# A change to a kernel

A Trainium2 kernel in raw Bass. Each change is traced through the code before it is run; then its result is given, and at the end why.

## The inputs

From the reference program:

~~~python
D_MODEL = 1024
BATCH = 1
SEQ = 1024
DEPTH = 1
DEC_BATCH = 8
DEC_SEQ = 4
PAST_LEN = 4096
PAGE_SIZE = 128
HEAD_DIM = 64
ATT_HEADS = 8
ATT_KV_HEADS = 2
ATT_REP = ATT_HEADS // ATT_KV_HEADS
CMP_BLOCK = 32
CMP_STRIDE = 16
CMP_HIDDEN = 64
SEL_BLOCK = 64
SEL_TOPN = 16
WINDOW = 512
SEL_Q_BLOCK = 64
WIN_Q_BLOCK = 128
N_BUCKETS = 32
MAX_DISTANCE = 128
SSD_HEADS = 8
SSD_HEAD_DIM = 64
SSD_GROUPS = 2
SSD_REP = SSD_HEADS // SSD_GROUPS
SSD_STATE = 64
SSD_CONV = 4
SSD_CHUNK = 128
D_ATT = ATT_HEADS * HEAD_DIM
D_SSD = SSD_HEADS * SSD_HEAD_DIM
D_MIX = D_ATT + D_SSD
D_KV = ATT_KV_HEADS * HEAD_DIM
D_CONV = D_SSD + 2 * SSD_GROUPS * SSD_STATE
D_FF = ((8 * D_MODEL // 3 + 255) // 256) * 256
OFF_KV = D_ATT
OFF_GATE = OFF_KV + 6 * D_KV
OFF_Z = OFF_GATE + 3 * ATT_HEADS
OFF_XBC = OFF_Z + D_SSD
OFF_DT = OFF_XBC + D_CONV
D_IN = OFF_DT + SSD_HEADS
RMS_EPS = 1e-6
SEL_FORCE = 1e30
kernel_name = 'hymba_nsa_ssd_step'
~~~

The reference program's inputs, by name, type and shape:

~~~text
x_prompt: float32 [1, 1024, 1024]
x_sample: float32 [8, 4, 1024]
cache_k_cmp: float32 [1, 320, 128, 2, 64]
cache_v_cmp: float32 [1, 320, 128, 2, 64]
cache_k_sel: float32 [1, 320, 128, 2, 64]
cache_v_sel: float32 [1, 320, 128, 2, 64]
cache_k_win: float32 [1, 8, 512, 2, 64]
cache_v_win: float32 [1, 8, 512, 2, 64]
state_conv: float32 [1, 8, 3, 768]
state_ssm: float32 [1, 8, 8, 64, 64]
page_table: int32 [8, 32]
norm_mix: float32 [1, 1024]
w_in: float32 [1, 1024, 2592]
q_norm: float32 [1, 64]
k_norm: float32 [1, 64]
cmp_pe: float32 [1, 2, 32, 64]
cmp_w1: float32 [1, 2, 32, 64, 64]
cmp_w2: float32 [1, 2, 64, 64]
rel_bias: float32 [32, 8]
conv_w: float32 [1, 4, 768]
conv_b: float32 [1, 768]
dt_bias: float32 [1, 8]
a_log: float32 [1, 8]
d_skip: float32 [1, 8]
ssd_norm: float32 [1, 512]
w_out: float32 [1, 1024, 1024]
norm_ffn: float32 [1, 1024]
w_gate: float32 [1, 1024, 2816]
w_up: float32 [1, 1024, 2816]
w_down: float32 [1, 2816, 1024]
~~~

## The kernel

This version passes the check below. Parts that the changes do not touch are left out, as marked.

~~~python
import math
from collections import deque, namedtuple
from contextlib import ExitStack, contextmanager
import numpy as np
import concourse.bass as bass
from concourse import mybir
from concourse.alu_op_type import AluOpType as ALU
ACT = mybir.ActivationFunctionType
AX = mybir.AxisListType
F32 = mybir.dt.float32
U32 = mybir.dt.uint32
I32 = mybir.dt.int32
P = 128
DM, SEQ, DB, DS, PAST, PAGE = 1024, 1024, 8, 4, 4096, 128
HD, NH, NG, REP = 64, 8, 2, 4
# ... lines 16 to 30 left out
TOK = SEQ + NS
# ... lines 32 to 145 left out
def stage_project(nc, io, m):
# ... lines 147 to 161 left out
    tokens = lambda p: slice(p * PIECE, (p + 1) * PIECE)
# ... lines 163 to 225 left out
    dt_parts = [(slice(0, P), slice(0, NT)), (slice(0, NS), slice(NT, NT + 1))]
# ... lines 227 to 242 left out
    with stage(nc, "x_loaded*3 raw_landed*3 first_landed*3 w_first w_hi w_ready x_root x_scaled x_turned u_whole u_hi u_ready projected taken_a "
                   "taken_v squared summed rooted turned_back copied_back stored*2 stored_v kept consts_in rest_in gains_in gains_turned gains_ready warmed pages_in "
                   "filled bias_mm bias_row bias_stored page_float page_row padded tapped conv_done silu_done "
# ... lines 246 to 279 left out
        with nc.Block() as block:
# ... lines 281 to 386 left out
            def _(pe):
# ... lines 388 to 411 left out
                def head_sums(i):
                    x_ = norms.index(i)
                    pe.wait_ge(s.squared, x_ + 1)
# ... lines 415 to 440 left out
                def compress(kv):
# ... lines 442 to 449 left out
                    for t in range(CSTRIDE):
                        for g in range(NG):
                            rows_ = slice(64 * g, 64 * g + 64)
# ... lines 453 to 527 left out
            def _(act):
# ... lines 529 to 535 left out
                def u_hi(j):
                    for h in range(2):
                        act.wait_ge(s.u_whole, 2 * j + h + 1)
                        nc.scalar.activation(u[:, HI, 4 * h:4 * h + 4, j * P:j * P + rows[j]],
                                             ut_of(j)[:, 4 * h:4 * h + 4, 0:rows[j]], ACT.Copy).then_inc(s.u_hi, 1)
                def w_hi(b, half):
# ... lines 542 to 547 left out
                    nc.scalar.activation(wp[:, b % W_RING, HI, 4 * half:4 * half + 4, 0:width],
                                         raw_of(q)[:, :, 0:width], ACT.Copy).then_inc(s.w_hi, 1)
                def take_conv(i):
# ... lines 551 to 556 left out
                    if p < 2:
                        nc.scalar.activation(ev[:, slot_of[b], lo:lo + PIECE], bank[:, 0:PIECE], ACT.Copy).then_inc(s.taken_a, 1)
                        return
                    nc.scalar.activation(ev[:, slot_of[b], lo:lo + PROMPT_END], bank[:, 0:PROMPT_END], ACT.Copy)
                    nc.scalar.activation(raws[:, b, :, 3:3 + DS], bank[:, PROMPT_END:PIECE].rearrange(
                        "p (b t) -> p b t", b=DB), ACT.Copy).then_inc(s.taken_a, 1)
                    taken(act, i)
                    if b == 0:
                        act.wait_ge(s.state_taken, 1)
                        act.wait_ge(s.padded, 1)
                        act.wait_ge(m.params_in, 16 * N_PARAMS)
                    nc.scalar.activation(m.xc[:, b, 0:SEQ], ev[:, slot_of[b], 0:SEQ], ACT.Identity,
                                         bias=m.convb[:, b:b + 1], scale=m.convw[:, 0, b:b + 1])
                    nc.scalar.activation(m.xc[:, b, SEQ:TOK].rearrange("p (b t) -> p b t", b=DB), raws[:, b, :, 0:DS],
                                         ACT.Identity, bias=m.convb[:, b:b + 1],
                                         scale=m.convw[:, 0, b:b + 1]).then_inc(s.tapped, 1)
                def shift(kv):
                    act.wait_ge(s.cmp_summed, kv + 1)
                    for g in range(NG):
                        y = nc.scalar.activation(up[:, kv, g, :], (SUMS, SIDE)[g][CHID:P, kv * P:kv * P + N_CMP + 2], ACT.Copy)
# ... lines 577 to 589 left out
                def square(i):
# ... lines 591 to 594 left out
                    nc.scalar.activation(sq[:, x_ % 2, :], m.bank[i % 4][:, 0:PIECE], ACT.Square).then_inc(s.squared, 1)
                def keys_hi(b):
# ... lines 597 to 600 left out
                    nc.scalar.activation(m.kd[0:64, br, 0, :], src[0:64, :], ACT.Copy, scale=-1.0)
                    nc.scalar.activation(m.kd[64:P, br, 1, :], src[64:P, :], ACT.Copy, scale=-1.0).then_inc(s.keys_hi, 1)
                    nc.scalar.activation(m.kd[0:64, br, 1, :], src[64:P, :], ACT.Copy, scale=-1.0).then_inc(s.keys_split, 1)
# ... lines 604 to 609 left out
                def copy_back(b, i):
# ... lines 611 to 621 left out
                    elif kind[b] == SMALL:
                        src = bank[0:r, 0:t * 32].rearrange("p (t c) -> p t c", t=t)
                        nc.scalar.activation(m.gates[0:r, lo:hi, :], src[:, :, 0:3 * NH], ACT.Sigmoid)
                        y = nc.scalar.activation(m.dt[0:r, lo:hi, 0:8], src[:, :, 3 * NH:32], ACT.Copy)
                    elif which in (3, 5):
                        act.wait_ge(s.tail_turned, 2)
                        y = nc.scalar.activation(m.v[0:r, lo:hi, 0 if which == 3 else 1, :], src, ACT.Copy)
                    else:
# ... lines 630 to 633 left out
                        y = nc.scalar.activation(kout[0:r, q % 2, 0:t * P], bank[0:r, 0:t * P], ACT.Copy)
# ... lines 635 to 661 left out
                for i, (b, p) in enumerate(items):
# ... lines 663 to 691 left out
                    if SOFTPLUS + 2 <= i < SOFTPLUS + 8:
                        b2 = i - SOFTPLUS - 2
                        act.wait_ge(s.conv_done, 2 * (b2 + 1))
                        nc.scalar.activation(m.xc[:, b2, :], m.xc[:, b2, :], ACT.Silu).then_inc(s.silu_done, 1)
                roots(N - 1)
            @block.gpsimd
            def _(pool):
# ... lines 699 to 719 left out
                y.then_inc(s.padded, 1)
# ... lines 721 to 727 left out
            def _(dve):
# ... lines 729 to 744 left out
                def u_lo(j):
                    r = slice(j * P, j * P + rows[j])
# ... lines 747 to 755 left out
                def taps(b):
                    dve.wait_ge(s.tapped, b + 1)
                    slot = ev[:, slot_of[b], :]
                    small = m.xc[:, b, SEQ:TOK].rearrange("p (b t) -> p b t", b=DB)
                    for k in range(1, 4):
                        y = nc.vector.scalar_tensor_tensor(m.xc[:, b, 0:SEQ], slot[:, k:k + SEQ], m.convw[:, k, b:b + 1],
                                                           m.xc[:, b, 0:SEQ], ALU.mult, ALU.add)
# ... lines 763 to 789 left out
                def add_halves(kv):
                    dve.wait_ge(s.shifted, kv + 1)
                    if kv == 0:
                        dve.wait_ge(s.padded, 1)
                    for rows_ in (slice(0, CHID), slice(CHID, P)):
# ... lines 795 to 925 left out
                            nc.vector.tensor_copy(tail_rows[:, lo * P:hi * P], SIDE[0:27, 0:(hi - lo) * P]
                                                  ).then_inc(s.tail_taken, 1)
                    for kv in range(2):
                        if i == step(kv, 4):
                            put_pe(kv)
                        if i == step(kv, 7):
                            take_compressed(kv)
                            if kv == 1:
                                nc.vector.tensor_copy(st[:, 0:2], st[:, 0:2]).then_inc(s.kc_stats, 1)
                    if kind[b] in (ROWS, ZGATE, SMALL):
                        take(i)
                    for kv in range(2):
                        if i == step(kv, 5):
                            add_halves(kv)
                    if i == SOFTPLUS:
                        low_steps()
                    if i == SOFTPLUS + 2:
                        steps()
                    if b == FIRST_NORM and p == 1:
                        norm_kc()
                    if i == KC_TURN + 1:
                        take_kc()
                    for b2 in backs:
                        if kind[b2] == NORM and i == back_at[b2] + 3:
                            keys_lo(b2)
                    if i - 1 in norms:
                        normed(i - 1)
                normed(N - 1)
def place_compression(nc, m):
    sb = Region(nc, m.work_end, m.mix_start)
    w = m.cmp = Buffers()
    w.w1 = sb("cmp_w1", [P, 2, 8, 2, CHID])
    return w
def by_head_pair(ap):
    return ap.rearrange("o b (i h) p n -> (h p) (o b) i n", h=2)
# ... lines 961 to 967 stand in the diff
    xe = sb("x_to_end", [P, 2, DSSD])
    xes = sb("x_to_end_s", [NS, DSSD])
    bt = sb("b_tok", [P, 2, P])
    cpad = sb("c_by_group", [P, NG, TOK])
    cm = sb("c_of_b", [P, NG, DB, NS])
    bm = sb("b_of_b", [NS, DB, P])
    states = sb("states", [P, NT + 1, 256])
    s0 = sb("state0", [P, DB, 256])
    diag = sb("dskip_diag", [P, 4, P])
    db = sb("dta_of_b", [NS, DB, 8])
    sums = sb("dta_sums", [P, 3, NT, 8])
    ex = sb("decays", [P, 3, NT, 8])
    sums_s = sb("dta_sums_s", [NS, 3, 8])
    ex_s = sb("decays_s", [NS, 3, 8])
    sums_b = sb("dta_sums_b", [P, DB, 8])
    ex_b = sb("decays_b", [P, DB, 8])
    dec = sb("decay_of_chunk", [P, NT, 4])
    dec_b = sb("decay_of_b", [P, DB, 4])
    n = NT + 1
    ysum = m.ysum
    junk = sb("junk_y", [P, 256])
    AC, TOT, DIFF = 0, 1, 2
    XT, SIDE, SEG0, TURN, Y, YO, ST = 0, 1, 2, 4, 5, 6, 7
    rows = [NS] + [P] * NT
    cols = [slice(SEQ, TOK)] + [slice(j * P, (j + 1) * P) for j in range(NT)]
    tile = [NT] + list(range(NT))
    xin = lambda i, k: m.xc[:, k, cols[i]]
    by_head = lambda ap: ap.rearrange("p (h d) -> p h d", h=8)
    per_head = lambda ap, r: ap.unsqueeze(2).broadcast_to([r, 8, HD])
    out = lambda i: m.mix[0:rows[i], tile[i], DATT:DM]
    decay = lambda i, kind: ex_s[:, kind, :] if i == 0 else ex[:, kind, i - 1, :]
    tri = lambda i: c("s_tri")[0:NS, 0:NS] if i == 0 else c("tri")
    strict_p = sb("strict", [P, P])
    strict_s = sb("strict_s", [NS, NS])
    strict = lambda i: strict_s[:, :] if i == 0 else strict_p[:, :]
    hd = by_head_pair
    chunks = sample_chunks()
    w = place_compression(nc, m)
    with stage(nc, "cmp_loaded padded zeroed db_ready sums_ready sums_taken ex_ready s0_turned s0_taken cm_ready cpad_ready diag_ready bm_ready "
                   "td_ready xt_ready seg_ready e_ready side_ready bt_ready m_ready xdt_ready xe_ready st_ready state_ready "
                   "yo_ready yo_taken y_ready y_taken gated squared sb_ready sb_added turned_out out_taken "
                   "act_c dve_c") as s:
        with nc.Block() as block:
            @block.tensor
            def _(pe):
                def sums_of_dta():
                    bank = m.bank[SIDE]
                    nc.tensor.matmul(bank[:, 0:64], c("tri"), m.dt[:, 0:NT, 8:16], start=True, stop=True)
                    nc.tensor.matmul(bank[:, 64:128], c("ones"), m.dt[:, 0:NT, 8:16], start=True, stop=True)
                    nc.tensor.matmul(bank[0:NS, 128:136], tri(0), m.dt[0:NS, NT, 8:16], start=True, stop=True)
                    nc.tensor.matmul(bank[0:NS, 136:144], c("s_ones")[0:NS, 0:NS], m.dt[0:NS, NT, 8:16], start=True, stop=True)
                    pe.wait_ge(s.db_ready, 1)
                    nc.tensor.matmul(bank[:, 144:208], c("ones")[0:NS, :], db[:, :, :], start=True,
                                     stop=True).then_inc(s.sums_ready, 1)
                def turn_states():
                    for b in range(DB):
                        for i in range(2):
                            t = nc.tensor.transpose(m.bank[4 + b // 2][:, (b % 2) * 256 + i * P:(b % 2) * 256 + (i + 1) * P],
                                                    m.hin[:, b, i, :, :], c("ident"))
                        if b % 2 == 1:
                            t.then_inc(s.s0_turned, 1)
                def front(i):
                    r = rows[i]
                    if i >= 1:
                        pe.wait_ge(s.xdt_ready, i)
                    for k in range(4):
                        x = nc.tensor.transpose(m.bank[XT][0:r, k * P:(k + 1) * P], xin(i, k), c("ident"))
                    x.then_inc(s.xt_ready, 1)
                    pe.wait_ge(s.td_ready, i + 1)
                    for h in range(2):
                        if i >= 1:
                            pe.wait_ge(s.e_ready, 2 * (i - 1) + h + 1)
                        nc.tensor.matmul(m.bank[SEG0 + h][0:r, 0:4 * r], strict(i), td[0:r, i % 2, 4 * h:4 * h + 4, 0:r],
                                         start=True, stop=True).then_inc(s.seg_ready, 1)
                    if i >= 1:
                        pe.wait_ge(s.m_ready, i)
# ... lines 1044 to 1049 stand in the diff
                                             start=True, stop=True)
                    x.then_inc(s.side_ready, 1)
                def back(i):
                    r, j = rows[i], i - 1
                    if i >= 1:
                        pe.wait_ge(s.bt_ready, i + 1)
                        pe.wait_ge(s.xe_ready, i + 1)
                        if i >= 2:
                            pe.wait_ge(s.state_ready, j)
                        if i >= 2:
                            pe.wait_ge(s.sb_added, i - 1)
                        else:
                            pe.wait_ge(s.s0_taken, 4)
                        for g in range(NG):
                            x = nc.tensor.matmul(m.bank[ST][64 * g:64 * g + 64, 0:256], bt[0:r, i % 2, 64 * g:64 * g + 64],
                                                 xe[0:r, i % 2, 256 * g:256 * (g + 1)], start=True, stop=True)
                        x.then_inc(s.st_ready, 1)
                        sample_state(i - 1)
                        pe.wait_ge(s.yo_taken, i)
                        for g in range(NG):
                            x = nc.tensor.matmul(m.bank[YO][0:r, 256 * g:256 * (g + 1)], cpad[:, g, cols[i]], states[:, j, :],
                                                 start=True, stop=True)
                        x.then_inc(s.yo_ready, 1)
                    else:
                        pe.wait_ge(s.cm_ready, 1)
                        pe.wait_ge(s.s0_taken, 4)
                        for g in range(NG):
                            for b in range(DB):
                                x = nc.tensor.matmul(m.bank[YO][0:r, 256 * g:256 * (g + 1)], cm[:, g, b, :], s0[:, b, :],
                                                     start=(b == 0), stop=(b == DB - 1))
                        x.then_inc(s.yo_ready, 1)
                    pe.wait_ge(s.m_ready, i + 1)
                    if i >= 1:
                        pe.wait_ge(s.y_taken, i)
                    else:
                        pe.wait_ge(s.diag_ready, 1)
# ... lines 1086 to 1090 left out
                    x.then_inc(s.y_ready, 1)
                def sample_state(b):
# ... lines 1093 to 1096 left out
                        x = nc.tensor.matmul(m.bank[ST][64 * g:64 * g + 64, 256:512], bm[:, b, 64 * g:64 * g + 64],
                                             xes[:, 256 * g:256 * (g + 1)], start=True, stop=True)
                    x.then_inc(s.sb_ready, 1)
                def turn_out(b):
                    if b < DB:
                        pe.wait_ge(s.sb_added, b + 1)
                    else:
                        pe.wait_ge(s.state_ready, NT)
                    if b >= 1:
                        pe.wait_ge(s.out_taken, b)
                    for i in range(2):
                        src = s0[:, b, i * P:(i + 1) * P] if b < DB else states[:, NT, i * P:(i + 1) * P]
                        x = nc.tensor.transpose(m.bank[TURN][:, i * P:(i + 1) * P], src, c("ident"))
                    x.then_inc(s.turned_out, 1)
                sums_of_dta()
                pe.wait_ge(m.ssm_loaded, 64)
                turn_states()
                for i in range(n + 1):
                    if i < n:
                        front(i)
                    if i >= 3:
                        turn_out(i - 3)
                    if i >= 1:
                        back(i - 1)
                turn_out(DB - 1)
                turn_out(DB)
            @block.scalar
            def _(act):
                chain = Chain(act, s.act_c)
                def exps(i):
                    r = rows[i]
                    if i >= 2:
                        act.wait_ge(s.y_ready, i - 1)
                    for h in range(2):
                        act.wait_ge(s.seg_ready, 2 * i + h + 1)
                        nc.scalar.activation(seg[0:r, i % 2, 4 * h:4 * h + 4, 0:r],
                                             m.bank[SEG0 + h][0:r, 0:4 * r].rearrange("p (h l) -> p h l", h=4),
                                             ACT.Exp).then_inc(s.e_ready, 1)
                def square(i):
                    act.wait_ge(s.gated, i + 1)
                    for g in range(NG):
                        x = nc.scalar.activation(junk[0:rows[i], :], out(i)[:, 256 * g:256 * (g + 1)], ACT.Square,
                                                 accum_out=ysum[0:rows[i], 0, i, g:g + 1])
                        chain(x)
                def take_out(b):
# ... lines 1142 to 1147 stand in the diff
                nc.scalar.activation(ex_b[:, :, :], sums_b[:, :, :], ACT.Exp).then_inc(s.ex_ready, 1)
                act.wait_ge(s.zeroed, 1)
                for i in range(n + 1):
                    if i < n:
                        exps(i)
                    if i >= 3:
                        take_out(i - 3)
# ... lines 1155 to 1162 stand in the diff
                    r = rows[i]
                    if i >= 2:
                        pool.wait_ge(s.seg_ready, 2 * (i - 1))
                    nc.gpsimd.tensor_tensor(td[0:r, i % 2, :, 0:r], tri(i).unsqueeze(1).broadcast_to([r, 8, r]),
                                            m.dt[0:r, tile[i], 8:16].unsqueeze(2).broadcast_to([r, 8, r]),
                                            ALU.mult).then_inc(s.td_ready, 1)
                def to_end(i):
                    r = rows[i]
                    pool.wait_ge(s.xdt_ready, i + 1)
                    if i >= 3:
                        pool.wait_ge(s.st_ready, i - 2)
                    dst = xes[:, :] if i == 0 else xe[:, i % 2, :]
                    nc.gpsimd.tensor_tensor(by_head(dst), by_head(xdt[0:r, i % 2, :]), per_head(decay(i, DIFF), r),
                                            ALU.mult).then_inc(s.xe_ready, 1)
                def gate(i):
# ... lines 1178 to 1184 stand in the diff
                nc.gpsimd.memset(states[:, 0, :], 0.0).then_inc(s.zeroed, 1)
                steps(1)
                pool.wait_ge(s.ex_ready, 1)
                for i in range(n + 1):
                    if i < n:
# ... lines 1190 to 1196 stand in the diff
            @block.vector
            def _(dve):
                chain = Chain(dve, s.dve_c)
                def prologue():
                    nc.vector.tensor_tensor(strict_s[:, :], c("s_ones")[0:NS, 0:NS], tri(0), ALU.subtract)
                    nc.vector.tensor_tensor(strict_p[:, :], c("ones"), c("tri"), ALU.subtract)
# ... lines 1203 to 1213 stand in the diff
                    chain(nc.vector.tensor_copy(sums_s[:, 0:2, :].rearrange("p a h -> p (a h)"), bank[0:NS, 128:144]))
                    nc.vector.tensor_copy(sums_b[:, :, :].rearrange("p b h -> p (b h)"), bank[:, 144:208])
                    nc.vector.tensor_tensor(sums[:, DIFF, :, :], sums[:, TOT, :, :], sums[:, AC, :, :], ALU.subtract)
                    nc.vector.tensor_tensor(sums_s[:, DIFF, :], sums_s[:, TOT, :], sums_s[:, AC, :],
                                            ALU.subtract).then_inc(s.sums_taken, 1)
                    dve.wait_ge(s.zeroed, 1)
                    for g in range(NG):
                        h = slice(64 * g, 64 * g + 64)
                        flat = cm[h, g, :, :]
                        i = nc.vector.tensor_copy(bass.AP(flat.tensor, flat.offset, [flat.ap[0], [NS + DS, DB], [1, DS]]),
                                                  m.xc[h, 5, SEQ:TOK].rearrange("p (b t) -> p b t", b=DB))
                    i.then_inc(s.cm_ready, 1)
                    nc.vector.tensor_tensor(
                        diag[:, :, :].rearrange("p k (h d) -> p k h d", h=2),
                        c("ident").rearrange("p (h d) -> p h d", h=2).unsqueeze(1).broadcast_to([P, 4, 2, HD]),
                        m.dskip[:, :].rearrange("p (k h) -> p k h", k=4).unsqueeze(3).broadcast_to([P, 4, 2, HD]),
                        ALU.mult).then_inc(s.diag_ready, 1)
                def start_states():
                    for k in range(4):
                        dve.wait_ge(s.s0_turned, k + 1)
                        nc.vector.tensor_copy(s0[:, 2 * k:2 * k + 2, :].rearrange("p b x -> p (b x)"),
                                              m.bank[4 + k][:, :]).then_inc(s.s0_taken, 1)
                def decays():
                    dve.wait_ge(s.ex_ready, 1)
                    for g in range(NG):
                        h = slice(64 * g, 64 * g + 64)
                        nc.vector.tensor_copy(dec[h, :, :], ex[h, TOT, :, 4 * g:4 * g + 4])
                        i = nc.vector.tensor_copy(dec_b[h, :, :], ex_b[h, :, 4 * g:4 * g + 4])
                    chain(i)
                def front(i):
                    r = rows[i]
                    dve.wait_ge(s.xt_ready, i + 1)
                    if i >= 2:
                        dve.wait_ge(s.y_ready, i - 1)
                        dve.wait_ge(s.xe_ready, i - 1)
                    nc.vector.tensor_tensor(by_head(xdt[0:r, i % 2, :]), by_head(m.bank[XT][0:r, :]),
                                            per_head(m.dt[0:r, tile[i], 0:8], r), ALU.mult).then_inc(s.xdt_ready, 1)
                    if i == 0:
                        start_states()
                    dve.wait_ge(s.side_ready, i + 1)
                    cb = m.bank[SIDE][0:r, P:P + 2 * r].rearrange("p (g l) -> p g l", g=NG)
                    nc.vector.tensor_copy(bt[0:r, i % 2, :], m.bank[SIDE][0:r, 0:P]).then_inc(s.bt_ready, 1)
                    chain(nc.vector.tensor_tensor(cb, cb, tri(i).unsqueeze(1).broadcast_to([r, NG, r]), ALU.mult))
                    if i == 0:
                        dve.wait_ge(s.bt_ready, 1)
                        nc.vector.tensor_tensor(bm[:, :, :], bt[0:NS, 0, :].unsqueeze(1).broadcast_to([NS, DB, P]),
                                                c("s_of_b")[0:NS, :].unsqueeze(2).broadcast_to([NS, DB, P]),
                                                ALU.mult).then_inc(s.bm_ready, 1)
                    for g in range(NG):
                        dve.wait_ge(s.e_ready, 2 * i + g + 1)
                        x = nc.vector.tensor_tensor(seg[0:r, i % 2, 4 * g:4 * g + 4, 0:r], seg[0:r, i % 2, 4 * g:4 * g + 4, 0:r],
                                                    cb[:, g, :].unsqueeze(1).broadcast_to([r, 4, r]), ALU.mult)
                    x.then_inc(s.m_ready, 1)
                def back(i):
                    r, j = rows[i], i - 1
                    if i >= 1:
                        dve.wait_ge(s.sb_ready, i)
                        if j >= 1:
                            dve.wait_ge(s.state_ready, j)
                        for k in range(REP):
                            x = nc.vector.scalar_tensor_tensor(states[:, j + 1, HD * k:HD * (k + 1)],
                                                               states[:, j, HD * k:HD * (k + 1)], dec[:, j, k:k + 1],
                                                               m.bank[ST][:, HD * k:HD * (k + 1)], ALU.mult, ALU.add)
                        x.then_inc(s.state_ready, 1)
                        b = j
                        for k in range(REP):
                            x = nc.vector.scalar_tensor_tensor(s0[:, b, HD * k:HD * (k + 1)], s0[:, b, HD * k:HD * (k + 1)],
                                                               dec_b[:, b, k:k + 1],
                                                               m.bank[ST][:, 256 + HD * k:256 + HD * (k + 1)], ALU.mult, ALU.add)
                        x.then_inc(s.sb_added, 1)
                    dve.wait_ge(s.yo_ready, i + 1)
                    nc.vector.tensor_tensor(by_head(out(i)), by_head(m.bank[YO][0:r, :]), per_head(decay(i, AC), r),
                                            ALU.mult).then_inc(s.yo_taken, 1)
# ... lines 1287 to 1292 stand in the diff
                        front(i)
                    if i == 0:
                        decays()
                    if i >= 1:
                        back(i - 1)
            @block.sync
            def _(sp):
                for kv in range(2):
                    for j in range(2):
                        src = io.cmp_w1[0, kv, 16 * j:16 * (j + 1), :, :].rearrange("(q s) d h -> (s d) q h", s=2)
                        sp.dma_start(w.w1[:, kv, :, j, :], src).then_inc(s.cmp_loaded, 16)
                for b in range(0, DB, 2):
                    sp.wait_ge(s.out_taken, b + 2)
# ... lines 1306 to 1314 stand in the diff
CW = CSTRIDE * DKV
def stage_prompt_attention(nc, io, m):
    c = m.c
    assert SEQ // SELB <= 16
    sb = Region(nc, m.prompt_att_start, m.work_end)
    BEHIND, RING_P, CC = 2, 3, 640
    psel = sb("p_sel", [P, RING_P, 2, SEQ])
    pwc = sb("p_win_cmp", [P, RING_P, 2, CC + P])
    SLOTS_P = 10
    pt = Region(nc, m.work_end, m.mix_start)("p_T", [P, 4, 2, 2, P])
    qs = sb("q_parts", [P, Q_UNITS, 2, 2, P], F32R)
    U = NT * NG * 2
    negmax = sb("neg_max", [P, U, 2, 3])
    sums = sb("row_sums", [P, U, 2, 3])
    scale = sb("row_scale", [P, U, 2, 3])
    qd, units = m.qd, UNITS
    CMP, SEL, WINB = 0, 1, 2
    win_tiles = lambda t: min(t, 4) + 1
    cmp_keys = lambda t: 8 * t + 7
    keys_of = lambda t, branch: (t + 1) * P if branch == 0 else win_tiles(t) * P
    def pt_slot(F):
        x = F % SLOTS_P
        if x < 4:
            return pt[:, x, :, :, :]
        if x >= 8:
            return m.mix[:, NT, 512 * (x - 8):512 * (x - 7)].rearrange("p (k r q) -> p k r q", k=2, r=2)
        return m.mix[:, 2 * (x - 4):2 * (x - 4) + 2, 3 * 256:DM].rearrange("p k (r q) -> p k r q", r=2)
    def tiles(u):
        t = units[u][0]
        return ([(SEL, k, k * P, P) for k in range(t + 1)] +
                [(WINB, t + 1 - win_tiles(t) + k, k * P, P) for k in range(win_tiles(t))] + [(CMP, 0, CC, P)])
    def fills(u):
        x = tiles(u)
        return [x[i:i + 2] for i in range(0, len(x), 2)]
    first_fill = [0]
    for u in range(U):
# ... lines 1351 to 1375 left out
    with stage(nc, "gates_out gates_in tables q_loaded*2 q_split zeroed cleared table_in*2 scored prepared exp_done rated scaled turned copied_v copied_a weighted o_taken dve_c pool_c") as s:
        def copied(engine, F):
            engine.wait_ge(s.copied_a if by_act[F] else s.copied_v, copies_before[F])
        with nc.Block() as block:
            @block.sync
            def _(sp):
# ... lines 1382 to 1394 left out
                for u in range(Q_RAW, U):
# ... lines 1396 to 1404 left out
                    if u == 14:
                        for i in range(4):
                            sp.dma_start(m.hin[:, :, i % 2, i // 2, :], by_head_pair(io.state_ssm)[:, :, i, :]
# ... lines 1408 to 1468 left out
            def copy(engine, v, f):
# ... lines 1470 to 1476 left out
                x = nc.scalar.activation(to, have, ACT.Copy) if by_act[F] else nc.vector.tensor_copy(to, have)
# ... lines 1478 to 1540 left out
            def _(dve):
# ... lines 1542 to 1574 left out
                def rate(u, part):
                    dve.wait_ge(s.exp_done, 4 * u + 2 * part + 2)
                    brs = slice(SEL, SEL + 1) if part == 0 else slice(CMP, WINB + 1, WINB - CMP)
# ... lines 1578 to 1639 left out
def sample_attention(nc, io, m, w):
# ... lines 1641 to 1659 left out
    copies_before = [sum(1 for x in ACT_FILLS[:f + 1] if x == ACT_FILLS[f]) for f in range(n_fills)]
    with stage(nc, "zeroed q_placed turned copied_v copied_a used grouped w2_in win_k_in win_v_in shifted added hidden_done projected "
                   "taken squared k_sums k_rstd k_normed c_scored c_ready c_exp c_weights imp_done masked "
                   "raw_taken s_taken s_ready s_exp w_taken w_ready w_exp "
                   "o_ready dve_c act_c") as s:
        def copied(engine, f):
            engine.wait_ge(s.copied_a if ACT_FILLS[f] else s.copied_v, copies_before[f])
        def used(engine, *fill):
            engine.wait_ge(s.used, at[fill] + 1)
        def chunk_here(engine, chunk):
            n = chunk_at[chunk]
            engine.wait_ge(m.ring_landed[n % RING], 16 * (n // RING + 1))
        def ring(chunk):
            return ring_slot(m, chunk_at[chunk])
        with nc.Block() as block:
            @block.sync
            def _(sp):
                vs = io.s_v_sel.rearrange("o b t g d -> t (o b) (g d)")
                vw = io.vw_new.rearrange("(b t) c -> t b c", b=DB)
                window = lambda src, hb: src.rearrange("o b (p k) g d -> p (o b) (k g d)", k=4)[:, hb * B4:(hb + 1) * B4, :]
                def load_values(hb):
                    bs = slice(hb * B4, (hb + 1) * B4)
                    sp.dma_start(w.wv[:, :, :], window(io.cache_v_win, hb)).then_inc(s.win_v_in, 16)
                    sp.dma_start(w.vn[:, :, 0, :], vs[:, bs, :]).then_inc(s.win_v_in, 16)
                    sp.dma_start(w.vn[:, :, 1, :], vw[:, bs, :]).then_inc(s.win_v_in, 16)
                def store(hb):
                    sp.wait_ge(s.o_ready, hb + 1)
                    sp.dma_start(m.os_dram[hb, :, :], w.os[:, hb, :]).then_inc(m.o_stored, 16)
                def load_w_out():
                    sp.wait_ge(s.turned, at["comp", 15, 7] + 1)
                    for k in range(W_OUT_EARLY):
                        sp.dma_start(m.w_out_raw[:, k, :], io.w_out[0, k * P:(k + 1) * P, :]).then_inc(m.w_out_in[k], 16)
                sp.wait_ge(s.zeroed, 1)
                for kv in range(2):
                    for g in range(NG):
                        sp.dma_start(w.w2[64 * g:64 * g + 64, kv, g * HD:(g + 1) * HD], io.cmp_w2[0, kv, :, :]
# ... lines 1696 to 1701 stand in the diff
                load_values(1)
                store(0)
                load_w_out()
                store(1)
                sp.wait_ge(m.ssd_stored, SSD_STORES)
            @block.gpsimd
            def _(pool):
                nc.gpsimd.memset(w.w2[:, :, :], 0.0)
                nc.gpsimd.memset(w.hid[:, 255:256], 0.0)
                nc.gpsimd.memset(w.pc[:, 255:256], 0.0)
                nc.gpsimd.memset(w.imp[:, 0:257:256], 0.0)
                nc.gpsimd.memset(w.score[:, SCORES - 1:SCORES], 2e30)
                nc.gpsimd.memset(w.q[:, :, :, :], 0.0).then_inc(s.zeroed, 1)
                for n, chunk in list(enumerate(chunks))[EARLY:]:
                    if n >= RING:
                        kind, hb, h, sh = chunks[n - RING][:4]
                        if kind == "comp":
                            pool.wait_ge(s.grouped, 4 * hb + 2 * h + sh + 1)
                        elif kind == "keys":
                            pool.wait_ge(s.turned, at["keys", hb, 4 * h + 2 * sh + 1, chunks[n - RING][4]] + 1)
                        else:
                            used(pool, "weights", hb, 4 * h + 2 * sh + 1)
                    gather(nc, io, m, n, chunk)
            @block.tensor
            def _(pe):
                def turn(f):
                    if f >= n_fills:
                        return
                    if f >= 3:
                        copied(pe, f - 3)
                    kind, hb, i = order[f][:3]
                    if kind == "comp":
                        u, q = hb, i
                        G = 2 * u + q // 4
                        pe.wait_ge(s.grouped, 2 * G + 2)
# ... lines 1737 to 1873 left out
            def copy(engine, f):
# ... lines 1875 to 1883 left out
                for to, src in parts:
                    if ACT_FILLS[f]:
                        x = nc.scalar.activation(to, src, ACT.Copy)
# ... lines 1887 to 1892 left out
            def _(act):
                chain = Chain(act, s.act_c)
                def shift(u):
# ... lines 1896 to 1898 left out
                    nc.scalar.activation(w.up[0:CHID, :], m.bank[u % 2][CHID:P, 0:256], ACT.Copy).then_inc(s.shifted, 1)
                    nc.scalar.activation(w.up[CHID:P, :], m.bank[u % 2][0:CHID, 256:512], ACT.Copy).then_inc(s.shifted, 1)
# ... lines 1901 to 1909 left out
                def ssd_scale(j, g):
                    r, tile = (NS, NT) if j == 0 else (P, j - 1)
                    part = m.mix[0:r, tile, DATT + 256 * g:DATT + 256 * (g + 1)]
                    nc.scalar.activation(part, part, ACT.Copy, scale=ysum[0:r, 2, j, g:g + 1])
                def squares(hb):
# ... lines 1915 to 1917 left out
                    nc.scalar.activation(w.kcT[:, :], w.kraw[:, hb, :], ACT.Square).then_inc(s.squared, 1)
# ... lines 1919 to 1928 left out
                def raw_scores(hb, j):
                    used(act, "keys", hb, j, 3)
                    if hb == 0 and j == 0:
                        act.wait_ge(m.ssd_stored, SSD_STORES)
                    if hb:
                        weights_turned(act, 7)
                    nc.scalar.activation(w.ss[:, DS + j * 512:DS + (j + 1) * 512], m.bank[(j + 1) % 2][:, :],
                                         ACT.Copy).then_inc(s.raw_taken, 1)
# ... lines 1937 to 1971 left out
            def _(dve):
# ... lines 1973 to 1982 left out
                def place_queries():
                    dve.wait_ge(s.zeroed, 1)
                    for g in range(NG):
                        rows = slice(64 * g, 64 * g + 64)
# ... lines 1987 to 2003 left out
                def key_sums(hb):
                    dve.wait_ge(s.squared, hb + 1)
# ... lines 2006 to 2054 left out
                def take_scores(hb, j):
                    used(dve, "keys", hb, j, 3)
                    if hb == 0 and j == 4:
                        dve.wait_ge(m.ssd_stored, SSD_STORES)
# ... lines 2059 to 2149 left out
    sb = Region(nc, m.sample_end, m.work_end - RING * HW_ * 4)
# ... lines 2151 to 2179 left out
def stage_finish_mixer(nc, io, m):
# ... lines 2181 to 2203 left out
    with stage(nc, "o_loaded x_loaded*3 w_hi w_split w_split_pool turned mT_hi mT_ready mixed h_ready h_stored h_normed "
                   "h_turned u_whole u_sum u_hi u_split h_root h_rstd act_c h_early") as s:
        with nc.Block() as block:
# ... lines 2207 to 2235 left out
            def _(act):
                chain = Chain(act, s.act_c)
                def mix_hi(j, halves=range(2)):
                    for h in halves:
# ... lines 2240 to 2243 left out
                        nc.scalar.activation(mT[:, j % 2, HI, 4 * h:4 * h + 4, 0:rows[j]], mixed_T(j, h),
                                             ACT.Copy).then_inc(s.mT_hi, 1)
# ... lines 2246 to 2251 left out
                for k in range(KT):
# ... lines 2253 to 2256 left out
                    nc.scalar.activation(wo[:, HI, k, :], raw[:, k, :], ACT.Copy, scale=gain).then_inc(s.w_hi, 1)
                for j in range(n + 1):
                    if j + 1 < n:
                        mix_hi(j + 1)
                    if j >= 1:
                        i = j - 1
                        statistics(i)
                        for p in {5: range(7)}.get(i, ()):
                            act.wait_ge(s.u_sum, 5)
                            x_hi = m.u[0, PRODUCTS[p], HI]
                            nc.scalar.activation(x_hi[:, :, :], m.u_whole[0, PRODUCTS[p]][:, :, :], ACT.Copy).then_inc(s.u_hi, 1)
                        for p in {NT - 2: range(len(FIRST))}.get(i, ()):
                            act.wait_ge(m.first_sum, sum(q in W_SUMS for q in FIRST[:p + 1]))
                            nc.scalar.activation(m.first_wp[p][:, HI, :, :], first_weights(m, p), ACT.Copy).then_inc(m.first_hi, 1)
# ... lines 2271 to 2327 left out
            def _(pool):
# ... lines 2329 to 2338 left out
                early_sum(EARLY_POOL[0], slice(0, QUARTER))
                pool.wait_ge(s.u_whole, 2 * NT)
                pool.wait_ge(m.early_sum, 1)
                early_sum(EARLY_POOL[1], slice(0, EARLY_COLS))
            @block.vector
            def _(dve):
# ... lines 2345 to 2350 left out
                def early_sum(i):
                    _, a, b, op = next(u for u in U_SUMS if u[0] == i)
                    cols = slice(0, EARLY_COLS)
# ... lines 2354 to 2478 left out
def stage_ffn(nc, io, m):
# ... lines 2480 to 2521 left out
    with stage(nc, "landed*2 w_sum w_hi w_split u_sum u_hi u_split m_done copied c_done silu_done g_ready "
# ... lines 2523 to 2525 left out
        with nc.Block() as block:
            @block.sync
            def _(sp):
# ... lines 2529 to 2531 left out
                def block_of(t, i):
                    b = g_block(i, t[1])
                    return slice(b, b + 1) if t[0] is None else bass.ds(t[0] + b, 1)
                def to_block(t, i, src):
                    return sp.dma_start(m.g_dram[:, block_of(t, i), :], src.unsqueeze(1))
                def store_rest(t, tg):
                    f = slice(2 * t[1], 2 * t[1] + 2) if t[0] is None else bass.ds(t[0] * 2 + 2 * t[1], 2)
# ... lines 2539 to 2555 left out
                def turn(t, more):
                    if more:
                        following = slice(t[1] + 1, t[1] + 2) if t[0] is None else bass.ds(t[0] + t[1] + 1, 1)
# ... lines 2559 to 2571 left out
                load(slice(0, 1), 1)
# ... lines 2573 to 2575 left out
            def _(act):
                def hi(t, side, p):
# ... lines 2578 to 2590 left out
                    nc.scalar.activation(wp[side, p][:, HI, :, :], src, ACT.Copy).then_inc(s.w_hi, 1)
                def copy(t, side, tg, i):
# ... lines 2593 to 2595 left out
                    nc.scalar.activation((s5 if i == 5 else s2)[:, :], bank(tg, i), ACT.Copy).then_inc(s.copied, 1)
# ... lines 2597 to 2599 left out
                def u_hi(p):
# ... lines 2601 to 2603 left out
                    nc.scalar.activation(m.u[1, i, HI][:, :, :], m.u_whole[1, i][:, :, :], ACT.Copy).then_inc(s.u_hi, 1)
# ... lines 2605 to 2674 left out
            def _(dve):
# ... lines 2676 to 2694 left out
                def u_sum(i):
                    _, a, b, op = next(u for u in U_SUMS if u[0] == i)
                    cols = slice(EARLY_COLS, QUARTER) if i in (*EARLY_POOL, *EARLY_DVE) else slice(0, QUARTER)
# ... lines 2698 to 2820 left out
def rest_rows(k):
    return slice(2 * QUARTER * k + NC, 2 * QUARTER * (k + 1))
# ... lines 2823 to 2866 left out
def down_sync(sp, s, d):
    def store(a, c, q):
        r, cols = 2 * QUARTER * a + P * q, slice(c * NC, (c + 1) * NC)
# ... lines 2870 to 2899 left out
def down_w_hi(nc, act, s, d, w):
# ... lines 2901 to 2907 left out
    nc.scalar.activation(d.w_hi[w % W_SLOTS][:, :], src, ACT.Copy).then_inc(s.wd_hi, 1)
def down_g_hi(nc, act, s, d, j):
    act.wait_ge(s.g_in[j % G_SLOTS], 16 * (j // G_SLOTS + 1))
    nc.scalar.activation(d.g_hi[j % G_SLOTS][:, :], d.g_x[j % G_SLOTS][:, :], ACT.Copy).then_inc(s.gd_hi, 1)
def down_scalar(nc, act, s, d):
    def rest_copy(c):
# ... lines 2914 to 2916 left out
        nc.scalar.activation(d.rest_low[0:NS, :], d.bank[D_REST_BANKS[c]][NS:2 * NS, :], ACT.Copy).then_inc(s.rest_low, 1)
    for j in range(2, D_STEPS):
        if j == D_EARLY:
            act.wait_ge(s.m_done, 28 * PAIRS)
        if j == 9:
            act.wait_ge(s.rest_in, 16)
            nc.scalar.activation(d.rest[:, :, 0:NS], d.rest_x[:, :, :], ACT.Copy).then_inc(s.rest_hi, 1)
# ... lines 2924 to 3034 left out
class Memory:
    def __init__(self, nc):
# ... lines 3037 to 3040 left out
        sb = Region(nc, start, end)
# ... lines 3042 to 3074 left out
        self.xc = sb("conv_out", [P, 6, TOK])
# ... lines 3076 to 3092 left out
def program(nc, io):
    m = Memory(nc)
    with (nc.semaphore("bias_in") as m.bias_in,
# ... lines 3096 to 3100 left out
          nc.semaphore("ssd_stored") as m.ssd_stored):
# ... lines 3102 to 3114 left out
_OUTS = [('y_prompt', (1, SEQ, DM)), ('y_sample', (DB, DS, DM))] + \
    [(f'p_{n}', (1, 1, SEQ, NG, HD)) for n in ('k_cmp', 'v_cmp', 'k_sel', 'v_sel')] + \
    [(f'p_{n}', (1, 1, WIN, NG, HD)) for n in ('k_win', 'v_win')] + \
    [('p_conv', (1, 1, 3, DCONV)), ('p_ssm', (1, 1, 8, HD, HD))] + \
# ... lines 3119 to 3142 left out
~~~

## The check

Each version is built for the chip and then run in the instruction-level simulator with its race detector on. The run must end, and the outputs must be finite and agree with the reference within bounds. A version can fail by a data race, a semaphore race, a deadlock, NaN or inf, wrong values, a read of memory that it has not written, or a refusal by the build. The simulator fills memory that was never written with NaN and refuses most reads of bytes that still belong to an earlier tile. The race detector takes semaphore waits and drains, with what follows from them, as order. Queue order serves between TensorE's matmuls and transposes, except in the row-tile case below; on another engine it does not order a compute instruction's write after an earlier compute instruction's read, whatever the distance. It also counts as data races, when nothing orders them, two engines on one PSUM bank and 32-partition quadrant, reads included; two matmuls from different row tiles of one tiling mode into one bank and quadrant; and two Pool instructions in which different Q7 cores both read or both write the same 16 partitions, the cores being counted from each operand's start partition. A wait on an engine's compute instruction covers its earlier compute instructions. Most reads of SBUF or PSUM bytes last written under another tensor's name are refused, padding included.

## Change 1, to the kernel above

~~~diff
--- before.py
+++ after.py
@@ -961,7 +961,7 @@
 def stage_ssd(nc, io, m):
     c = m.c
     sb = Region(nc, m.qT_start, m.work_end - (RING - EARLY) * HW_ * 4)
-    hout = sb("state_out", [P, DB + 1, 2, NG, HD])
+    hout = m.hout = sb("state_out", [P, DB + 1, 2, NG, HD])
     td = sb("dt_steps", [P, 2, 8, P])
     seg = sb("seg", [P, 2, 8, P])
     xdt = sb("xdt", [P, 2, DSSD])
@@ -1044,6 +1044,7 @@
                     else:
                         pe.wait_ge(s.sums_taken, 1)
                         pe.wait_ge(s.cpad_ready, 1)
+                        pe.wait_ge(s.padded, 1)
                     nc.tensor.transpose(m.bank[SIDE][0:r, 0:P], xin(i, 4), c("ident"))
                     for g in range(NG):
                         x = nc.tensor.matmul(m.bank[SIDE][0:r, P + g * r:P + (g + 1) * r], xin(i, 4), cpad[:, g, cols[i]],
@@ -1142,6 +1143,10 @@
                     act.wait_ge(s.turned_out, b + 1)
                     nc.scalar.activation(hout[:, b, :, :, :].rearrange("p i g n -> p (i g n)"), m.bank[TURN][:, 0:256],
                                          ACT.Copy).then_inc(s.out_taken, 1)
+                for g in range(NG):
+                    h = slice(64 * g, 64 * g + 64)
+                    x = nc.scalar.activation(cpad[h, g, :], m.xc[h, 5, :], ACT.Copy)
+                x.then_inc(s.cpad_ready, 1)
                 act.wait_ge(s.sums_taken, 1)
                 nc.scalar.activation(ex[:, :, :, :], sums[:, :, :, :], ACT.Exp)
                 nc.scalar.activation(ex_s[:, :, :], sums_s[:, :, :], ACT.Exp)
@@ -1155,8 +1160,8 @@
                     if i >= 2:
                         square(i - 2)
                 take_out(DB - 1)
+                take_out(DB)
                 square(n - 1)
-                take_out(DB)
             @block.gpsimd
             def _(pool):
                 def steps(i):
@@ -1178,7 +1183,6 @@
                     pool.wait_ge(s.y_taken, i + 1)
                     nc.gpsimd.tensor_tensor(out(i), out(i), m.z[0:rows[i], tile[i], :],
                                             ALU.mult).then_inc(s.gated, 1)
-                nc.gpsimd.memset(cpad[:, :, :], 0.0).then_inc(s.padded, 1)
                 steps(0)
                 nc.gpsimd.memset(cm[:, :, :, :], 0.0)
                 nc.gpsimd.memset(ysum[:, 0, :, :], 1.0)
@@ -1190,7 +1194,7 @@
                         to_end(i)
                     if i + 2 < n:
                         steps(i + 2)
-                    if i >= 1:
+                    if 1 <= i < n:
                         gate(i - 1)
                     if i < EARLY:
                         gather(nc, io, m, i, chunks[i])
@@ -1203,11 +1207,9 @@
                     nc.vector.tensor_tensor(db[:, :, :], m.dt[0:NS, NT, 8:16].unsqueeze(1).broadcast_to([NS, DB, 8]),
                                             c("s_of_b")[0:NS, :].unsqueeze(2).broadcast_to([NS, DB, 8]),
                                             ALU.mult).then_inc(s.db_ready, 1)
-                    dve.wait_ge(s.padded, 1)
                     for g in range(NG):
-                        h = slice(64 * g, 64 * g + 64)
-                        i = nc.vector.tensor_copy(cpad[h, g, :], m.xc[h, 5, :])
-                    i.then_inc(s.cpad_ready, 1)
+                        i = nc.vector.memset(cpad[64 * (1 - g):64 * (1 - g) + 64, g, :], 0.0)
+                    i.then_inc(s.padded, 1)
                     dve.wait_ge(s.sums_ready, 1)
                     bank = m.bank[SIDE]
                     chain(nc.vector.tensor_copy(sums[:, 0:2, :, :].rearrange("p a j h -> p (a j h)"), bank[:, 0:128]))
@@ -1287,6 +1289,9 @@
                     dve.wait_ge(s.y_ready, i + 1)
                     dve.wait_ge(s.yo_taken, i + 1)
                     nc.vector.tensor_tensor(out(i), out(i), m.bank[Y][0:r, :], ALU.add).then_inc(s.y_taken, 1)
+                    if i == n - 1:
+                        dve.wait_ge(s.y_taken, n)
+                        nc.vector.tensor_tensor(out(i), out(i), m.z[0:r, tile[i], :], ALU.mult).then_inc(s.gated, 1)
                 prologue()
                 for i in range(n + 1):
                     if i < n:
@@ -1306,9 +1311,6 @@
                     for i in range(4):
                         sp.dma_start(hd(io.s_ssm)[:, b:b + 2, i, :], hout[:, b:b + 2, i % 2, i // 2, :]
                                      ).then_inc(m.ssd_stored, 16)
-                sp.wait_ge(s.out_taken, DB + 1)
-                for i in range(4):
-                    sp.dma_start(hd(io.p_ssm)[:, 0, i, :], hout[:, DB, i % 2, i // 2, :]).then_inc(m.ssd_stored, 16)
                 sp.wait_ge(s.cmp_loaded, 16 * 4)
 W_OUT_EARLY, SPLIT_BY_POOL = KT // 2, (1, 3)
 SUBS = PAGE // CSTRIDE
@@ -1696,6 +1698,8 @@
                                      ).then_inc(s.w2_in, 16)
                 sp.dma_start(w.wk[:, :, :], window(io.cache_k_win, 0)).then_inc(s.win_k_in, 16)
                 load_values(0)
+                for i in range(4):
+                    sp.dma_start(by_head_pair(io.p_ssm)[:, 0, i, :], m.hout[:, DB, i % 2, i // 2, :]).then_inc(m.ssd_stored, 16)
                 sp.wait_ge(s.turned, at["win", 0, 3] + 1)
                 sp.dma_start(w.wk[:, :, :], window(io.cache_k_win, 1)).then_inc(s.win_k_in, 16)
                 used(sp, "weights", 0, 9)
~~~

### Trace

1. The hunks in order.
   - `hout` is also bound as `m.hout`; no size change.
   - PE `front(0)` gains `pe.wait_ge(s.padded, 1)`.
   - ACT gains two copies `m.xc[h, 5, :]` into `cpad[h, g, :]`, incrementing `s.cpad_ready`.
   - ACT's tail order becomes `take_out(DB)`, then `square(n - 1)`.
   - Pool loses the memset of all of `cpad`, with its `s.padded` increment.
   - Pool's `gate(i - 1)` runs for `1 <= i < n` instead of `i >= 1`.
   - DVE's prologue loses the wait on `s.padded` and the `cpad` copies; it gains two half memsets that increment `s.padded`.
   - DVE `back(n - 1)` gains a wait on `s.y_taken`, a multiply of `out(i)` by `m.z`, and an increment of `s.gated`.
   - SP in the SSD stage loses the four `p_ssm` stores and the wait on `s.out_taken` at `DB + 1`.
   - SP in `sample_attention` gains these four stores from `m.hout`, incrementing `m.ssd_stored`.

2. `cpad`: is every byte written before PE reads it? For g=0 DVE zeroes partitions 64 to 127 and ACT copies into 0 to 63. For g=1 DVE zeroes 0 to 63 and ACT copies into 64 to 127. Each covers the full TOK = 1056 columns, so the two engines' writes are disjoint and together complete. SBUF fp32 operands at partitions 0 and 64 are legal for both engines, and the ACT copy keeps input and output on the same partitions.

   PE waits `cpad_ready` 1 and `padded` 1 in the `else` branch for i=0, before the first matmul on `cpad`. Each increment sits on the second of two instructions, and a wait covers the earlier one. Later trips follow on PE's queue. This closes.

3. Does a lost wait carry another order? DVE's old wait on `padded` ordered Pool's first memset only. Pool's `cm`, `ysum` and `states` memsets are covered by `zeroed`, which DVE still waits for before writing `cm`. PE used to receive DVE's early writes through `cpad_ready` as well. `strict_s` and `strict_p` come before `db_ready` on DVE, and PE waits `db_ready` in `sums_of_dta`; `front(0)` also waits `sums_taken`. Nothing printed is uncovered.

4. Can the new waits hang? ACT's copies stand in front of `act.wait_ge(s.sums_taken, 1)` and wait on nothing in the stage. DVE's memsets stand before `dve.wait_ge(s.sums_ready, 1)`. PE's `sums_of_dta` needs only `db_ready`, which DVE gives earlier. No cycle appears.

5. ACT's tail, with n = 9 and DB = 8. In the loop i = 3..9 gives `take_out(0..6)` and i = 2..9 gives `square(0..7)`. After it come `take_out(7)`, `take_out(8)`, `square(8)`. PE's `turn_out(7)` waits `out_taken` 7 and `turn_out(8)` waits `out_taken` 8, both supplied in that order by ACT, so moving `take_out(8)` forward blocks nobody.

6. The moved stores. `SSD_STORES` total: the SSD loop over b = 0, 2, 4, 6 gives 16 stores and the moved block 4, so the total is as before. Who writes `m.hout[:, DB]`? ACT's `take_out(8)`, under the same tensor, in the stage before; the boundary code of `stage` is not printed, but the stage's semaphores and buffers are reused across it.

   Could a sample buffer overwrite `hout` first? ACT's `raw_scores(0, 0)` and DVE's `take_scores(0, 4)` wait for `m.ssd_stored` at `SSD_STORES`, now including the moved four. SP issues them after `load_values(0)`, ahead of its wait on `turned` for the "win" fill, so the waits can be met on the printed lines. The old stores could also be in flight into this stage, so those waits guarded the same bytes.

7. The gate split. Pool's loop runs i = 0..9; `gate(i - 1)` now runs for i = 1..8, giving `gate(0)` to `gate(7)`, eight increments of `s.gated`. DVE at `back(8)` gives the ninth. Total 9, and `square(8)` waits 9, so the count suffices.

   DVE's operands: `out(8)` is in SBUF and `m.z[0:r, tile[8], :]` is the tensor Pool used, both read on all 128 partitions. The read after write on `out(8)` is closed by `dve.wait_ge(s.y_taken, n)`, since `y_taken` 9 is this DVE add.

8. Who meets each wait on `gated`? ACT's `square(i)` does `act.wait_ge(s.gated, i + 1)`. For `square(0)` the value 1 is expected from Pool's `gate(0)`; a middle trip, `square(4)`, expects 5. For `square(7)` the value 8 is meant to be `gate(7)`. With two engines incrementing, 8 can also be seven Pool increments (`gate(0..6)`) plus DVE's one.

   Does anything order DVE's increment after `gate(7)`? DVE's `back(8)` waits on `sb_ready` 8, `state_ready` 7, `yo_ready` 9, `y_ready` 9 and its own `yo_taken` 9 and `y_taken` 9.

9. Following these back to Pool. PE's `back(8)` waits `xe_ready` 9, which is Pool's `to_end(8)`. In Pool's trip i = 8 the code runs `to_end(i)` first, then `gate(7)`. So Pool's contribution to `y_ready` 9 lies before `gate(7)`, not after. `td_ready` 9 comes from `steps(8)` in trip i = 6, also before.

   Following them back to ACT: `e_ready` 18 is `exps(8)`, in ACT's trip i = 8, before `square(7)` in trip i = 9. PE's `turn_out(6)` before `back(8)` waits `out_taken` 6, that is `take_out(5)`, also in ACT's trip i = 8. DVE itself contains no printed wait on `gated`.

   So no chain of waits places `gate(7)` before DVE's final multiply. If Pool is slow at `gate(7)`, DVE can raise `gated` to 8 first.

10. Consequence: `square(7)` could be released with `out(7)` still being multiplied by Pool, so its read is also unordered against that write. `square(6)`, at 7, has the same weakness only if Pool trails further: DVE's increment comes after `to_end(8)`, which follows `gate(6)` on Pool's queue. The Trainium skill's GPSIMD page warns that consecutive Pool instructions are no barrier between the Q7 cores, so even that order is weak. The case of value 8 needs no such argument.

11. Weighing. `cpad`, the tail order and the moved stores close on the printed waits. The fault is `s.gated`, which now has two unordered incrementing engines and an intermediate wait at 8 that either can meet. The usual timing would probably have Pool arrive first and give right numbers, but the detector goes by waits, not by timing. The semaphore fault at that wait is met ahead of the data race on `out(7)` that follows from it. The forecast is a semaphore race.

Verdict before the run: it fails with a semaphore race (chance of passing: 6 in 100).

### Result

The version failed with a semaphore race.

~~~text
SemaphoreRace: DVE (I-9228) increments semaphore 205:gated_0 from 8 to 9 and is not ordered after Activation (I-8862)'s wait for it >= 8, which can be met by Pool (I-8960) (incremented it to 8) and also by this update: on hardware the wait may pass after either.
~~~

## Trying a fix

Steps 8 to 10 found this: I-8862 is the wait of `square(7)` for `gated` 8, I-8960 is Pool's `gate(7)`, and I-9228 is the multiply in DVE's `back(8)`. A repair must order that multiply after Pool's eighth increment; a DVE wait supplies it.

~~~diff
--- before.py
+++ after.py
@@ -1291,4 +1291,5 @@
                     nc.vector.tensor_tensor(out(i), out(i), m.bank[Y][0:r, :], ALU.add).then_inc(s.y_taken, 1)
                     if i == n - 1:
+                        dve.wait_ge(s.gated, n - 1)
                         dve.wait_ge(s.y_taken, n)
                         nc.vector.tensor_tensor(out(i), out(i), m.z[0:r, tile[i], :], ALU.mult).then_inc(s.gated, 1)
~~~

Only Pool can raise `gated` to 8 before DVE passes the new wait, so DVE's increment follows every increment that `square(0)` to `square(7)` count. `gate(7)` needs `y_taken` 8 from DVE's `back(7)`, already done, and `to_end(8)` needs `xdt_ready` 9 from `front(8)`, so no cycle appears. The remaining risk is a second fault hidden so far, most likely around the moved stores from `m.hout`; it looks small. Chance of passing: 85 in 100.

The patched version passed the check.

The pass confirms that the new wait removes the reported fault under the check; the patched version was not run on a chip. It cures the fault and keeps every hunk, but gives up the overlap of DVE's last multiply with `gate(7)`. "A repair must order that multiply after Pool's eighth increment" is too strong: ordering its increment after ACT's wait, or a separate semaphore, would also serve.

## Why change 1 failed

By the detector's rule for a counted wait, an increment that the wait did not count is safe when ordered after the wait, or after the increments that it counted. In the first kernel Pool alone incremented `gated`, once per gate in queue order.

A chip could be harmed: the failing code lets `square(7)` read `out(7)` while Pool still multiplies it, spoiling `ysum`. That schedule was not run.

The trace in hindsight. The forecast of a semaphore race was right. Steps 8 and 9 decided it: the count of seven plus one, and the chain ending at `to_end(8)`, agree with the message.

Step 10 is false in "so even that order is weak". Every core finishes its share of `gate(6)` before its share of `to_end(8)`, and a wait on `to_end(8)` covers `gate(6)`, so `gated` is already 7 before DVE's increment; the wait for 7 is safe. The skill's warning concerns a following instruction, not a wait on completion.

Step 6 rested on left-out lines: the stage boundary, the sample buffers' addresses and the value of `SSD_STORES`. Step 11 therefore claims too much in saying that the moved stores close on the printed waits: SP's wait on `s.out_taken` at `DB + 1` is gone, and no printed wait orders the stores after `take_out(8)`. The patched version keeps the moved stores and the `cpad` split and passes, so those doubts settle as far as the check goes. It also lacks the race on `out(7)` of steps 10 and 11, since 8 now means that `gate(7)` is done.

To carry over. When part of a counted loop moves to a second engine and keeps incrementing the same semaphore, check each intermediate wait for whether the new engine's increment can stand in for a missing one of the first engine.
